# A change to a kernel

A Trainium2 kernel in raw Bass for eight cores. Each change is traced through the code before it is run; then its result is given, and at the end why.

## The inputs

From the reference program:

~~~python
D_MODEL = 1024
BATCH = 1
SEQ = 1024
DEPTH = 1
CHUNK = 64
CONV_DIM = 512
CONV_GROUPS = 8
CONV_WIDTH = 31
N_HEADS = 8
N_KV_HEADS = 2
HEAD_DIM = 64
GQA = N_HEADS // N_KV_HEADS
Q_DIM = N_HEADS * HEAD_DIM
KV_DIM = N_KV_HEADS * HEAD_DIM
MIX_DIM = CONV_DIM + Q_DIM
IN_DIM = 2 * CONV_DIM + Q_DIM + 2 * KV_DIM
WINDOW = 128
WINDOW_CHUNKS = WINDOW // CHUNK
BAND = WINDOW_CHUNKS * CHUNK
D_FF = 2816
N_SUB = 3
RES_WEIGHTS = (0.5, 1.0, 0.5)
EPS = 1e-6
NEG_INF = -1e30
kernel_name = "hymba_conformer_swa_sink_alibi_macaron"
_drawn_inputs = setup_inputs
def setup_inputs(seed: int = 0) -> dict:
    key = jax.random.key(seed)
    ks = jax.random.split(key, 20)
    f32 = jnp.float32
    def nrm(k, shape, fan_in):
        return jax.random.normal(k, shape, f32) * (fan_in ** -0.5)
    return {
        "x": jax.random.normal(ks[0], (BATCH, SEQ, D_MODEL), f32),
        "c": jax.random.normal(ks[1], (BATCH, D_MODEL), f32),
        "ada_w": nrm(ks[2], (DEPTH, D_MODEL, 3 * N_SUB * D_MODEL), D_MODEL),
        "ada_b": 0.01 * jax.random.normal(ks[3], (DEPTH, 3 * N_SUB * D_MODEL), f32),
        "norm_pre": 1.0 + 0.01 * jax.random.normal(ks[4], (DEPTH, N_SUB, D_MODEL), f32),
        "norm_post": 1.0 + 0.01 * jax.random.normal(ks[5], (DEPTH, N_SUB, D_MODEL), f32),
        "ffn1_w_gate": nrm(ks[6], (DEPTH, D_MODEL, D_FF), D_MODEL),
        "ffn1_w_up": nrm(ks[7], (DEPTH, D_MODEL, D_FF), D_MODEL),
        "ffn1_w_down": nrm(ks[8], (DEPTH, D_FF, D_MODEL), D_FF),
        "ffn2_w_gate": nrm(ks[9], (DEPTH, D_MODEL, D_FF), D_MODEL),
        "ffn2_w_up": nrm(ks[10], (DEPTH, D_MODEL, D_FF), D_MODEL),
        "ffn2_w_down": nrm(ks[11], (DEPTH, D_FF, D_MODEL), D_FF),
        "mix_w_in": nrm(ks[12], (DEPTH, D_MODEL, IN_DIM), D_MODEL),
        "conv_w": nrm(ks[13], (DEPTH, CONV_WIDTH, 1, CONV_DIM), CONV_WIDTH),
        "conv_b": 0.01 * jax.random.normal(ks[14], (DEPTH, CONV_DIM), f32),
        "conv_ln_g": 1.0 + 0.01 * jax.random.normal(ks[15], (DEPTH, CONV_DIM), f32),
        "conv_ln_b": 0.01 * jax.random.normal(ks[16], (DEPTH, CONV_DIM), f32),
        "attn_sinks": jax.random.normal(ks[17], (DEPTH, N_HEADS), f32),
        "mix_w_out": nrm(ks[18], (DEPTH, MIX_DIM, D_MODEL), MIX_DIM),
    }
def setup_inputs(seed=0):
    import zlib
    import numpy as np
    out = dict(_drawn_inputs(seed))
    spreads = {}
    factors = {'ada_b': 4.024,
     'norm_pre': 7.872,
     'norm_post': 8.0,
     'conv_b': 64.0,
     'conv_ln_g': 64.0,
     'conv_ln_b': 64.0,
     'attn_sinks': 8.0}
    for name, (base, spread) in spreads.items():
        noise = np.random.default_rng([zlib.crc32(name.encode()), seed]).standard_normal(out[name].shape)
        drawn = base * np.exp(spread * noise) if base else spread * noise
        out[name] = __import__('jax').numpy.asarray(drawn.astype(out[name].dtype))
    for name, factor in factors.items():
        out[name] = (out[name] * factor).astype(out[name].dtype)
    return out
~~~

## The kernel

This version passes the check below. Parts that the changes do not touch are left out, as marked.

~~~python
import numpy as np
import concourse.bass as bass
import concourse.mybir as mybir
from contextlib import ExitStack
from itertools import islice
from concourse.bass_utils import run_bass_kernel_spmd
F32, F32R = mybir.dt.float32, mybir.dt.float32r
ALU, ACT, AX = mybir.AluOpType, mybir.ActivationFunctionType, mybir.AxisListType
N_CORES = 8
P = 128
SEQ, D = 1024, 1024
KT = D // P
OWN = SEQ // N_CORES
CH = 64
HALO = CH
FF = 2816
NF = FF // P
NU = FF // (2 * P)
CONV, TAPS = 512, 31
CT = CONV // P
NH, HD = 8, 64
# ... lines 22 to 25 left out
BLK = 2048
RAW = 8
WS = 5
TOK = (HALO + OWN, HALO + OWN, OWN)
# ... lines 30 to 36 left out
TILES = ([("q", 0), ("q", 1)] + [(t, j) for j in range(CT) for t in "ba"] + [("k", 0), ("v", 0)]
         + [("q", 2), ("q", 3)])
NT = len(TILES)
GLU = 2 + 2 * CT
NEAR = CH // 2
DIAGS = 19
ADA = KT // 2
ROW_MODS = {0: (0, 1, 2, 3), 5: (0, 1, 2, 3), 6: (2, 3), 7: (2, 3), 8: (0, 1, 2, 3)}
PAIR = 2 * P
def ada_blocks(*mods):
    return [("ada", ADA * m + n) for m in mods for n in range(ADA)]
# ... lines 48 to 55 stand in the diff
        return [("g2", f + 1, half) for half in range(2) if f + 1 < NU] + [("dn", 1, f)]
# ... lines 57 to 67 stand in the diff
OUT_ORDER = (2, 3, 0, 1)
# ... lines 69 to 81 stand in the diff
WEIGHTS = [b for b in STREAM if b[0] not in ("ada", "in", "out")]
WN = {b: n for n, b in enumerate(WEIGHTS)}
# ... lines 84 to 86 left out
EARLY = ("g2", 1, 0)
# ... lines 88 to 96 stand in the diff
        if b in IN_PLACE:
# ... lines 98 to 112 left out
def build_program():
# ... lines 114 to 124 left out
    def sb(name, shape, dt=F32):
        return ctx.enter_context(nc.sbuf_tensor(name, shape, dt))
    def sem(name):
        return ctx.enter_context(nc.semaphore(name))
    with ctx:
# ... lines 130 to 136 left out
        x_own, x_halo = sb("x_own_sb", [P, D]), sb("x_halo_sb", [P, D])
# ... lines 138 to 140 left out
        gate_h, yh = ybuf[:, D // 2:D], ybuf[:, 0:D // 2]
# ... lines 142 to 144 left out
        gate_b = sb("gate_b", [P, D])
# ... lines 146 to 154 left out
        hf = hf_buf[:, :].rearrange("p (n t) -> p n t", n=2)
# ... lines 156 to 170 left out
        ident, ones, fold = sb("ident", [P, P]), sb("ones", [P, P]), sb("fold", [P, P])
# ... lines 172 to 174 left out
        amul, gcol = sb("amul", [P, 3, KT]), sb("gcol", [P, 3, KT])
# ... lines 176 to 182 left out
        pgu = ctx.enter_context(nc.psum_tensor("pgu", [P, 4 * 512], F32))
        py = ctx.enter_context(nc.psum_tensor("py", [P, D], F32))
        ph = ctx.enter_context(nc.psum_tensor("ph", [P, D], F32))
        def bank(n):
            return pgu[:, n * 512:(n + 1) * 512]
        def h_view(s):
            return h[:, 0:KT * 2 * TOK[s]].rearrange("p (k c) -> p k c", k=KT)
        T = TOK[0]
# ... lines 191 to 203 left out
        s_view = sbuf_s[:, :].rearrange("p (i k) -> p i k", i=NH)
# ... lines 205 to 215 stand in the diff
        c_in, cols_in, x_in, xh_in = sem("c_in"), sem("cols_in"), sem("x_in"), sem("xh_in")
        y_out = sem("y_out")
        const_r, dist_r, iota_r, lnh_r = sem("const_r"), sem("dist_r"), sem("iota_r"), sem("lnh_r")
        c_mm, thc_r, silu_r = sem("c_mm"), sem("thc_r"), sem("silu_r")
        thcol_r, silucol_r = sem("thcol_r"), sem("silucol_r")
        row_mm, row_r, col_mm, grp_r = sem("row_mm"), sem("row_r"), sem("col_mm"), sem("grp_r")
# ... lines 222 to 228 stand in the diff
        act1_hi_r, act1_lo_r = sem("act1_hi_r"), sem("act1_lo_r")
        half_r, mean0_r = sem("half_r"), sem("mean0_r")
        gB_r, uB_r, th_r = sem("gB_r"), sem("uB_r"), sem("th_r")
        g_sum, sg_r, u_sum, a_r = sem("g_sum"), sem("sg_r"), sem("u_sum"), sem("a_r")
        th2_r, sg2_r, a2_r, a2_mm, act2_hi_r, act2_lo_r = (
            sem("th2_r"), sem("sg2_r"), sem("a2_r"), sem("a2_mm"), sem("act2_hi_r"), sem("act2_lo_r"))
        gdiag_r, gb_mm, gb_r = sem("gdiag_r"), sem("gb_mm"), sem("gb_r")
        hsq_r, hs_mm, gh_r, fold_r = sem("hsq_r"), sem("hs_mm"), sem("gh_r"), sem("fold_r")
        x1_r, x1h_r = sem("x1_r"), sem("x1h_r")
# ... lines 238 to 242 left out
        s_mm, s_r, mx_r, p_r, pn_r = sem("s_mm"), sem("s_r"), sem("mx_r"), sem("p_r"), sem("pn_r")
        pT_mm, pTa_r, pTv_r, o_mm = sem("pT_mm"), sem("pTa_r"), sem("pTv_r"), sem("o_mm")
# ... lines 245 to 248 left out
        act_self, dve_self, pool_self = sem("act_self"), sem("dve_self"), sem("pool_self")
# ... lines 250 to 270 left out
            return raw[:, slot, :], raw_in[slot], 16 * (turn + 1)
# ... lines 272 to 278 stand in the diff
            return py[:, half * 512:half * 512 + 4 * HALO]
# ... lines 280 to 292 left out
        def used(b):
            if b[0] == "gu":
                return up_mm, b[1] + 1
# ... lines 296 to 302 stand in the diff
                n = OUT_ORDER.index(b[1])
                return (py_mm, 4) if 2 * n + 2 == KT else (out_mm, 2 * n + 2)
            return proj_mm, 2 * b[1] + 2
        def split_at(b):
            return WN[b] + 1 + min(WN[b] + 1, len(HALVED))
# ... lines 308 to 314 stand in the diff
        @block.sync
        def _(sp):
            sp.dma_start(c_row[:, :], c_d).then_inc(c_in, 16)
            sp.dma_start(cols[:, :], cols_d).then_inc(cols_in, 16)
# ... lines 319 to 322 left out
            for b in STREAM:
# ... lines 324 to 330 left out
                elif old[0] == "ada":
                    sp.wait_ge(ada_used, 2 * (DVE_ADAS.index(old) + 1))
                elif old[:2] == ("dn", 0) or old[0] in ("in", "out"):
                    sp.wait_ge(*used(old))
                else:
# ... lines 336 to 346 stand in the diff
            pool.memset(ones[:, :], 1.0)
# ... lines 348 to 374 left out
        def _(a):
            one = Chain(a, act_self)
            act_fn = nc.scalar.activation
            def split_hi(b, first=0, end=BLK):
                src, landed, count = raw_at(b)
                a.wait_ge(landed, count)
                if WN[b] >= WS:
                    a.wait_ge(*used(WEIGHTS[WN[b] - WS]))
                act_fn(split_of(b)[0][:, first:end], src[:, first:end], ACT.Copy).then_inc(hi_r, 1)
# ... lines 384 to 389 left out
            def halo_sq(n, src):
                act_fn(act[:, 4 * P:8 * P], src, ACT.Square, accum_out=ssq[:, n, 1:2]).then_inc(hsq_r, 1)
            def halo_root(n):
                a.wait_ge(hs_mm, n + 1)
                act_fn(root[:, n, 1:2], halo_sum(n), ACT.Sqrt, bias=eps_col[:, :], scale=1.0 / D).then_inc(ssqh_r, 1)
            loads = iter(range(8))
            def first_copy(n):
# ... lines 397 to 399 left out
                act_fn(first_row[:, n % 2, :], first_at(n)[0], ACT.Copy).then_inc(row_r, 1)
            def first_group(half):
                a.wait_ge(row_mm, PE_ADAS.index(GROUPS[0][2 * half + 1]) + 1)
                act_fn(mod_rows[0][half], (ph[:, 512:1024], bank(3))[half], ACT.Copy).then_inc(grp_r, 1)
# ... lines 404 to 410 stand in the diff
            def half_root(k, n):
# ... lines 412 to 422 left out
            def pre_norm(s):
                for n in range(2):
# ... lines 425 to 430 stand in the diff
                    return
                n, T = 2 * s + jj, TOK[s]
                a.wait_ge(t_mm, n + 1)
                a.wait_ge(mods_r, mods_at(3 * s + 1, 2 * jj))
                if n >= 2:
                    a.wait_ge(h_lo_r, n - 1)
                for i in range(2):
                    j = 2 * jj + i
# ... lines 439 to 444 stand in the diff
                return act_fn(h2[:, j, at], src, ACT.Identity, bias=modcol[:, 3, j:j + 1], scale=amul[:, 1, j:j + 1])
            def mixer_own(jj):
                a.wait_ge(mods_r, mods_at(4))
# ... lines 448 to 459 left out
            def ffn1():
                for f in range(NF):
# ... lines 462 to 479 left out
                    act_fn(uB[:, :], up[:, T:2 * T], ACT.Copy).then_inc(uB_r, 1)
                    if f + 3 < NF:
# ... lines 482 to 487 stand in the diff
                    a.wait_ge(down_mm, NF // 2 + f - 2)
                act_fn(act2(f)[:, 0:2 * P], bank(2 + f % 2)[:, 0:2 * P], ACT.Copy).then_inc(act2_hi_r, 1)
# ... lines 490 to 501 stand in the diff
                    act_fn(th[:, :], bank(f % 2)[:, 0:2 * P], ACT.Tanh, scale=0.5).then_inc(th2_r, 1)
                    if f == GATE2:
# ... lines 504 to 506 left out
            def gate(s):
# ... lines 508 to 530 stand in the diff
            act_fn(ybuf[:, :], pgu[:, 0:D], ACT.Tanh, scale=0.5).then_inc(thc_r, 1)
# ... lines 532 to 541 left out
            h_hi(0, 3)
# ... lines 543 to 558 stand in the diff
                    a.wait_ge(u_r, j - 1)
                act_fn(th_of(j)[:, NEAR:T], bank((2 * j + 2) % 4)[:, NEAR:T], ACT.Tanh, scale=0.5).then_inc(pth_r, 1)
            def evict(ti):
# ... lines 562 to 564 left out
                if kind == "q":
                    last = act_fn(q_buf[:, :, j, :], src[:, HALO:T].rearrange("p (c t) -> p c t", c=2), ACT.Copy,
                                  scale=float(HD) ** -0.5)
# ... lines 568 to 584 left out
            def exps(kv):
                heads = slice(4 * kv, 4 * kv + 4)
                a.wait_ge(mx_r, kv + 1)
                for i in range(4 * kv, 4 * kv + 4):
# ... lines 589 to 608 stand in the diff
            for ti in range(GLU + 2, NT):
                evict(ti)
            tap_diags(DIAGS + 6, PE_TAPS)
# ... lines 612 to 628 stand in the diff
            act_fn(mix_a[:, :, :].rearrange("p g (c t) -> p c g t", c=2),
                   ph[:, 0:512].rearrange("p (c g t) -> p c g t", c=2, g=4), ACT.Copy).then_inc(o_hi_r, 1)
# ... lines 631 to 634 left out
            for ct in range(CT):
                last = act_fn(ybuf[:, 512 + P * ct:512 + P * (ct + 1)], cacc[:, ct, :], ACT.Tanh,
# ... lines 637 to 645 stand in the diff
            ffn2()
            post_norm(2)
        @block.vector
        def _(dve):
            one = Chain(dve, dve_self)
            TTo, TS, STT = nc.vector.tensor_tensor, nc.vector.tensor_scalar, nc.vector.scalar_tensor_tensor
            def split_lo(b):
                dve.wait_ge(hi_r, split_at(b))
                hi, lo = split_of(b)
                TTo(lo, raw_at(b)[0], hi.bitcast(F32), ALU.subtract).then_inc(lo_r, 1)
# ... lines 656 to 663 left out
            def ada(b, r):
                src, landed, count = raw_at(b)
# ... lines 666 to 668 left out
                half = src[:, r * D:(r + 1) * D]
# ... lines 670 to 677 left out
            def modulation(m, first, end, group=None):
                s, part, at = m // 3, m % 3, slice(first, end)
                sums = modacc[:, m, at]
                if group is not None:
                    dve.wait_ge(col_mm, ADA + group + 1)
                    c = 2 * GROUPS[group].index(("ada", ADA * m + first // 2))
                    for n in range(0, end - first, CT):
                        one(nc.vector.tensor_reduce(modacc[:, m, first + n:first + n + CT],
                                                    partial_sums(group, c + n, c + n + CT), AX.X, ALU.add))
                elif m == 0:
                    dve.wait_ge(col_mm, end // 2)
                    sums = first_at(first // 2)[1]
                else:
                    dve.wait_ge(ada_used, 2 * (DVE_ADAS.index(("ada", ADA * m + (end - 1) // 2)) + 1))
                def of(n):
                    return cols[:, n + first:n + end]
                ins = STT(modcol[:, m, at], sums, 0.5, of(ADAB + KT * m),
                          ALU.mult, ALU.add)
                if part == 1:
                    one(ins)
                    ins = STT(amul[:, s, at], modcol[:, m, at], 1.0, of(NPRE + KT * s),
                              ALU.add, ALU.mult)
                if part == 2:
                    one(ins)
                    ins = STT(gcol[:, s, at], modcol[:, m, at], RES[s], of(NPOST + KT * s), ALU.mult, ALU.mult)
                ins.then_inc(mods_r, 1)
            def gate_diag(s):
                dve.wait_ge(mods_r, mods_at(3 * s + 2))
                for j in range(KT):
                    last = TS(gate_buf[s][:, j * P:(j + 1) * P], ones[:, :], gcol[:, s, j:j + 1], None, ALU.mult)
                last.then_inc(gdiag_r, 1)
# ... lines 709 to 781 left out
            def ffn1():
                for f in range(NF):
# ... lines 784 to 789 left out
                    TTo(gs[:, :], G[:, 0:T], gB[:, :], ALU.add).then_inc(g_sum, 1)
                    if f:
# ... lines 792 to 799 stand in the diff
                        gate_diag(0)
                    dve.wait_ge(th_r, f + 1)
                    STT(sg[:, 0:T], th[:, 0:T], 1.0, gs[:, :], ALU.add, ALU.mult).then_inc(sg_r, 1)
                    dve.wait_ge(uB_r, f + 1)
                    TTo(us[:, :], up[:, 0:T], uB[:, :], ALU.add).then_inc(u_sum, 1)
                    dve.wait_ge(u_sum, f + 1)
                    dve.wait_ge(sg_r, f + 1)
# ... lines 807 to 812 stand in the diff
                at = act2(f)
                TTo(at[:, 2 * P:4 * P], bank(2 + f % 2)[:, 0:2 * P], at[:, 0:2 * P].bitcast(F32),
                    ALU.subtract).then_inc(act2_lo_r, 1)
# ... lines 816 to 829 stand in the diff
                    dve.wait_ge(sg2_r, f + 1)
# ... lines 831 to 837 left out
            def residual(s):
# ... lines 839 to 845 left out
# ... lines 846 to 856 stand in the diff
# ... lines 857 to 860 left out
            def halo_input():
                dve.wait_ge(ssqh_r, 3)
                InverseNorm(r_x, 2, 1).all()
# ... lines 864 to 869 stand in the diff
# ... lines 870 to 884 left out
            def halo_gate():
                dve.wait_ge(gh_r, 1)
                dve.wait_ge(hsq_r, 2)
                TTo(yh, ph[:, 0:512], gate_h, ALU.mult)
# ... lines 889 to 928 left out
# ... lines 929 to 941 stand in the diff
# ... lines 942 to 964 left out
            def conv_taps(count):
                for ct, tap in islice(taps, count):
                    conv_tap(ct, tap)
# ... lines 968 to 981 left out
            def weights(kv):
                heads = slice(4 * kv, 4 * kv + 4)
                dve.wait_ge(p_r, kv + 1)
                one(TTo(sm[:, DEN, heads], sm[:, SUMS, heads], sm[:, ES, heads], ALU.add))
                one(nc.vector.reciprocal(sm[:, RDEN, heads], sm[:, DEN, heads]))
                for i in range(4 * kv, 4 * kv + 4):
                    last = TS(s_view[:, i, :], s_view[:, i, :], sm[:, RDEN, i:i + 1], None, ALU.mult)
# ... lines 989 to 1013 stand in the diff
            one(TTo(ln_var[:, :], ln_var[:, :], ln_r[:, :], ALU.mult))
# ... lines 1015 to 1023 left out
            last.then_inc(laf_r, 1)
# ... lines 1025 to 1041 stand in the diff
            residual(2)
        @block.tensor
        def _(pe):
# ... lines 1045 to 1048 left out
            def transposes(s):
                T = TOK[s]
# ... lines 1051 to 1056 stand in the diff
                        last.then_inc(t_mm, 1)
# ... lines 1058 to 1063 left out
            def own_transposes():
                pe.wait_ge(gb_r, 1)
                pe.wait_ge(gh_r, 1)
# ... lines 1067 to 1072 stand in the diff
                        last.then_inc(to_mm, 1)
# ... lines 1074 to 1079 left out
            def keep_busy(dst, count):
                for _ in range(count):
                    mm(dst[:, 0:2 * P], ident[:, :], dist[:, :, :].rearrange("p c k -> p (c k)"), start=True, stop=True)
            def halo_total(n):
                pe.wait_ge(fold_r, 2)
                pe.wait_ge(hsq_r, n + 1)
                mm(halo_sum(n), fold[:, :], ssq[:, n, 1:2], start=True, stop=True).then_inc(hs_mm, 1)
            def row_part(m, blocks, tiles=range(KT)):
                for i in blocks:
                    src, landed, count = raw_at(("ada", ADA * m + i))
# ... lines 1090 to 1095 left out
            def group_mm(g, blocks):
                for i in blocks:
                    src, landed, count = raw_at(GROUPS[g][i])
                    pe.wait_ge(landed, count)
                    dst = group_dst(g, i)
                    for k in range(KT):
                        q = slice(32 * (k % 4), 32 * (k % 4) + 32)
                        last = mm(dst[q, :], silu_pad[:, k, :], src[:, k * PAIR:(k + 1) * PAIR], start=k < 4, stop=k >= 4)
                    last.then_inc(row_mm, 1)
            def group_cols(g, cols):
                for j in cols:
                    last = nc.tensor.transpose(turned_rows(g, j), mod_rows[min(g, 1)][j // CT][:, j % CT * P:(j % CT + 1) * P],
                                               ident[:, :])
# ... lines 1109 to 1116 stand in the diff
                pe.wait_ge(landed, count)
                if n >= 2:
                    pe.wait_ge(mods_r, mods_at(1, 2 * (n - 2)))
# ... lines 1120 to 1220 left out
            def own_rows(f):
                b = ("dn", 0, f // 2)
                wait_split(pe, b)
                pe.wait_ge(act1_lo_r, f + 1)
                (hi, lo), (w_h, w_l) = act1_split(f), halves(b)[f % 2]
                for n in range(2):
                    d = slice(n * 512, (n + 1) * 512)
                    mm(py[:, d], hi, w_h[:, d], start=f == 0, stop=False)
                    mm(py[:, d], hi, w_l[:, d], start=False, stop=False)
                    last = mm(py[:, d], lo, w_h[:, d], start=False, stop=f == NF - 1)
                    if f == NF - 1:
                        last.then_inc(py_mm, 1)
                if f % 2 and f < NF - 1:
                    last.then_inc(down_mm, 1)
# ... lines 1235 to 1250 left out
            def gate_part(s, parts):
# ... lines 1252 to 1258 stand in the diff
            def ffn1():
                for f in range(2, NF):
# ... lines 1261 to 1265 left out
                    if f > 2:
                        own_rows(f - 2)
# ... lines 1268 to 1275 stand in the diff
                    pe.wait_ge(act2_lo_r, f - 1)
# ... lines 1277 to 1279 left out
            def ffn2():
                hv = h_view(2)
                for f in range(NU):
                    if f >= 2:
                        pe.wait_ge(a2_r, f - 1)
                    for half in range(2):
# ... lines 1286 to 1288 left out
                        wait_split(pe, b)
# ... lines 1290 to 1298 stand in the diff
                                pe.wait_ge(h_lo_r, 4 + 1)
                            for k, i in tiles:
                                last = mm(bank(f % 2), hv[:, k, OWN:2 * OWN], hi[:, i, :], start=False, stop=k == KT - 1)
# ... lines 1302 to 1310 stand in the diff
                        gate(2)
# ... lines 1312 to 1319 left out
            ffn1()
# ... lines 1321 to 1336 stand in the diff
                pe.wait_ge(landed, count)
                w = src[:, (ti % 2) * D:(ti % 2 + 1) * D]
                at = slice({"q": HALO, "a": NEAR, "b": NEAR}.get(TILES[ti][0], 0), T)
                for k in tiles:
                    last = mm(bank(ti % 4)[:, at], w[:, k * P:(k + 1) * P], h2[:, k, at], start=k == 0, stop=k == KT - 1)
                if k == KT - 1:
                    last.then_inc(proj_mm, 1)
            def tile(ti):
                if ti >= 4:
                    kind, j = TILES[ti - 4]
                    if kind == "b":
                        pe.wait_ge(pth_r, j + 1)
                    elif kind == "a":
                        pe.wait_ge(u_r, j + 1)
                    else:
                        pe.wait_ge(kvq_r, j + 1 if kind == "q" else 3)
                part(ti, range(KT))
# ... lines 1354 to 1360 left out
            def out_rows(*kts):
                src, landed, count = raw_at(("out", kts[0] // 2))
# ... lines 1363 to 1365 left out
                for n in range(2):
# ... lines 1367 to 1370 left out
                    if kt == CT - 1:
                        last.then_inc(py_mm, 1)
                if kt != CT - 1:
                    last.then_inc(out_mm, 2)
# ... lines 1375 to 1385 stand in the diff
                tile(ti)
# ... lines 1387 to 1391 left out
            for kv in range(2):
                rows = slice(kv * HD, (kv + 1) * HD)
                for c in range(2):
                    for g in range(2):
                        i = 2 * c + g
                        last = mm(bank(kv)[:, i * P:(i + 1) * P],
                                  q_buf[rows, c, 2 * g:2 * g + 2, :].rearrange("p g t -> p (g t)"),
# ... lines 1399 to 1418 stand in the diff
                    at = (4 * kv + 2 * c) * P
# ... lines 1420 to 1438 stand in the diff
def kernel(x, c, ada_w, ada_b, norm_pre, norm_post, ffn1_w_gate, ffn1_w_up, ffn1_w_down,
# ... lines 1440 to 1459 left out
    both = np.stack([arr(w)[0].reshape(2, KT // 2, P, NU, 2 * P) for w in (ffn2_w_gate, ffn2_w_up)], axis=4)
# ... lines 1461 to 1468 left out
        at = starts[kind](j)
# ... lines 1470 to 1473 left out
        at = [kt * P] if kt < CT else [CONV + (kt - 4) * HD, CONV + kt * HD]
# ... lines 1475 to 1493 left out
~~~

## The check

Each version is built for the chip and then run in the instruction-level simulator with its race detector on. The run must end, and the outputs must be finite and agree with the reference within bounds. A version can fail by a data race, a semaphore race, a deadlock, NaN or inf, wrong values, a read of memory that it has not written, or a refusal by the build. The simulator fills memory that was never written with NaN and refuses most reads of bytes that still belong to an earlier tile.

## Change 1, to the kernel above

~~~diff
--- before.py
+++ after.py
@@ -48,8 +48,6 @@
 def spread(blocks, steps):
     return [[b for n, b in enumerate(blocks) if n * steps // len(blocks) == i] for i in range(steps)]
 def unit_down(f):
-    if f < 3:
-        return [("dn", 0, 0)] if f == 2 else []
     return [("dn", 0, f // 2)] if f % 2 else []
 def unit_blocks(w, f):
     if w:
@@ -57,11 +55,11 @@
     todo = [("gu", f + 3)] if f + 3 < NF else []
     return todo if f else [("gu", 2)] + todo
 INPUT_BY = ("SSSV", "SVSS")
-GATE2 = 6
+GATE2 = 7
 ADA2 = ada_blocks(6, 7)
 ADA0 = ada_blocks(0, 1)
 LATE = ADA2[4:6]
-ADA1_UNITS = (2, 4, 5, 6, 8, 9, 10, 12, 13, 14, 16, 18, NF - 2, NF - 1)
+ADA1_UNITS = (3, 4, 5, 6, 8, 9, 10, 12, 13, 14, 16, 18, NF - 2, NF - 1)
 ADA1 = [[b for b, u in zip(ada_blocks(2, 3) + ADA2[0:2] + ada_blocks(4), ADA1_UNITS) if u == f] for f in range(NF)]
 GATE1, GATE_2 = ada_blocks(5), ada_blocks(8)
 CONV_DVE, CONV_PE = (0, 1, 2), (3,)
@@ -69,13 +67,13 @@
 PE_TAPS = TAPS * len(CONV_PE)
 POOL_DIAG = [n % 5 in (1, 3) if n < DIAGS else n % 4 == 1 for n in range(PE_TAPS)]
 GROUPS = [GATE1, ADA2[2:4] + ADA2[6:8], GATE_2]
-MIX = [*GROUPS[0], ("in", 0), ("in", 1), ("g2", 0, 0), ("in", 2), ("g2", 0, 1), ("in", 3), ("g2", 1, 0), ("in", 4),
-       ("g2", 1, 1), ("in", 5), ("dn", 1, 0), ("in", 6), ("out", 2), ("out", 3), ("out", 0), ("out", 1), *LATE,
-       *GROUPS[1], *GROUPS[2]]
+MIX = [*GROUPS[0], ("in", 0), ("in", 1), ("g2", 0, 0), ("in", 2), ("g2", 0, 1), ("in", 3), ("g2", 1, 0), ("in", 4), ("in", 5),
+       ("in", 6), ("out", 2), *GROUPS[1][:2], ("out", 3), *GROUPS[1][2:], ("out", 0), LATE[0], ("out", 1), LATE[1],
+       *GROUPS[2][:2], ("g2", 1, 1), *GROUPS[2][2:], ("dn", 1, 0)]
 STREAM = [ADA0[0], ADA0[4], ("gu", 0)] + [ADA0[n] for n in (1, 5, 2, 6)] + [("gu", 1), ADA0[7], ADA0[3]]
-for unit in range(NF):
+for unit in range(NF - 1):
     STREAM += unit_down(unit) + unit_blocks(0, unit) + ADA1[unit]
-STREAM += MIX
+STREAM += ADA1[NF - 1] + unit_down(NF - 1) + MIX
 for unit in range(NU):
     STREAM += [b for b in unit_blocks(1, unit) if b not in MIX]
 AT = {b: n for n, b in enumerate(STREAM)}
@@ -88,9 +86,10 @@
 AHEAD = (EARLY, ("g2", 1, 1), ("dn", 1, 0))
 IN_PLACE = (("g2", 0, 0), ("g2", 0, 1), *AHEAD)
 DN_SLOTS = 2
-FREED = [*[("in", n) for n in range(NT // 2)], GROUPS[1][0], ("out", 2), ("out", 3), LATE[0], ("out", 0), LATE[1], ("out", 1),
-         *GROUPS[1][1:], *GROUPS[2]]
-LATER = [*GROUPS[1][1:], *GROUPS[2], *[("g2", 2, half) for half in range(2)], ("dn", 1, 1)]
+OUT_PARTS = (slice(0, 512), slice(512, 768), slice(768, D))
+FREED = [*[("in", n) for n in range(NT // 2)], *GROUPS[1], ("out", 2), ("out", 3), LATE[0], ("out", 0), LATE[1], ("out", 1),
+         *GROUPS[2]]
+LATER = [("out", 1), LATE[1], *GROUPS[2], *[("g2", 2, half) for half in range(2)], ("dn", 1, 1)]
 def raw_homes():
     home, held, oldest = {}, [[] for _ in range(RAW)], list(range(RAW))
     for b in STREAM:
@@ -205,11 +204,11 @@
         gate_buf = (ybuf, gate_b, x_halo)
         first_row = xn[:, 0:2 * PAIR].rearrange("p (i n) -> p i n", i=2)
         def turned_rows(g, j):
-            dst = (ph, py, ph)[g]
+            dst = (ph, pgu[:, D:2 * D], ph)[g]
             return dst[:, (j * P + (0, 512)[g == 0]) % D:][:, 0:P]
         def partial_sums(g, first, end):
             at = (first * P + (0, 512)[g == 0]) % D
-            parts = (ph, py, ph)[g][:, at:at + (end - first) * P].rearrange("p (j q r) -> p j q r", q=4, r=32)
+            parts = (ph, pgu[:, D:2 * D], ph)[g][:, at:at + (end - first) * P].rearrange("p (j q r) -> p j q r", q=4, r=32)
             return parts[:, :, :, 0]
         raw_in = [sem(f"raw_in{i}") for i in range(RAW)]
         early_in = [sem(f"early_in{i}") for i in range(WS)]
@@ -222,7 +221,7 @@
         ada_used, mods_r = sem("ada_used"), sem("mods_r")
         hi_r, lo_r = sem("hi_r"), sem("lo_r")
         ssq_r, ssqh_r, xhat_r, xhath_r = sem("ssq_r"), sem("ssqh_r"), sem("xhat_r"), sem("xhath_r")
-        t_mm, h_hi_r, h_lo_r = sem("t_mm"), sem("h_hi_r"), sem("h_lo_r")
+        t_mm, h_hi_r, h_lo_r, hi0_r = sem("t_mm"), sem("h_hi_r"), sem("h_lo_r"), sem("hi0_r")
         to_mm, th_mm, h2a_r, h2v_r = sem("to_mm"), sem("th_mm"), sem("h2a_r"), sem("h2v_r")
         gate_mm, up_mm, g2_mm, down_mm = sem("gate_mm"), sem("up_mm"), sem("g2_mm"), sem("down_mm")
         halo_mm, py_mm = sem("halo_mm"), sem("py_mm")
@@ -272,7 +271,7 @@
         def group_dst(g, i):
             if g == 0:
                 return (ph[:, 512:1024] if i < 2 else bank(3))[:, i % 2 * PAIR:(i % 2 + 1) * PAIR]
-            return (None, pgu, ph)[g][:, i * PAIR:(i + 1) * PAIR]
+            return (None, pgu[:, D:2 * D], ph)[g][:, i * PAIR:(i + 1) * PAIR]
         def own_bank(jj):
             return bank(jj)[:, 0:2 * OWN]
         def halo_bank(half):
@@ -296,7 +295,7 @@
             if b[0] == "g2":
                 return g2_mm, 2 * b[1] + b[2] + 1
             if b[0] == "dn" and b[1] == 0:
-                return (py_mm, 2) if 2 * b[2] + 2 == NF else (down_mm, b[2] + 1)
+                return (halo_mm, 1) if 2 * b[2] + 2 == NF else (down_mm, b[2] + 1)
             if b[0] == "dn":
                 return down_mm, NF // 2 + b[2]
             if b[0] == "out":
@@ -308,7 +307,7 @@
         def split_of(b):
             return w_hi[:, WN[b] % WS, :], w_lo[:, WN[b] % WS, :]
         def mods_at(m, j=KT - 1):
-            return {1: 2 * (j // 2) + 2, 2: 9, 3: 10, 4: 12, 5: 13, 6: 15, 7: 14 if j < CT else 16, 8: 17}[m]
+            return {1: 2 * (j // 2) + 2, 2: 9, 3: 10, 4: 12, 5: 13, 6: 15, 7: 14 if j < CT else 16, 8: 18}[m]
         def wait_split(eng, b):
             eng.wait_ge(lo_r, split_at(b))
         block = ctx.enter_context(nc.Block())
@@ -336,11 +335,10 @@
                     wait_split(sp, old)
                 dst, landed, _ = raw_at(b)
                 sp.dma_start(dst, sources[b[0]](b)).then_inc(landed, 16)
-            for n in range(2):
-                d = slice(n * D // 2, (n + 1) * D // 2)
+            for n, d in enumerate(OUT_PARTS):
                 sp.wait_ge(x1_r, 5 + n)
                 sp.dma_start(y_d[:, d], x_own[:, d]).then_inc(y_out, 16)
-            sp.wait_ge(y_out, 32)
+            sp.wait_ge(y_out, 16 * len(OUT_PARTS))
         @block.gpsimd
         def _(pool):
             one = Chain(pool, pool_self)
@@ -404,7 +402,7 @@
             def group_rows(g):
                 a.wait_ge(row_mm, PE_ADAS.index(GROUPS[g][-1]) + 1)
                 a.wait_ge(col_mm, ADA + g)
-                act_fn(x_halo[:, :], (None, pgu, ph)[g][:, 0:PAIR * len(GROUPS[g])], ACT.Copy).then_inc(grp_r, 1)
+                act_fn(x_halo[:, :], (None, pgu[:, D:2 * D], ph)[g][:, 0:PAIR * len(GROUPS[g])], ACT.Copy).then_inc(grp_r, 1)
             def load_table(fn):
                 n = next(loads)
                 act_fn(loaded[:, n:n + 1], eps_col[:, :], fn)
@@ -425,6 +423,8 @@
                     d = slice(n * 512, (n + 1) * 512)
                     a.wait_ge(x1_r, 2 * s - 1 + n)
                     act_fn(sbuf_s[:, d], x_own[:, d], ACT.Square, accum_out=half_ssq[:, 2 * s - 1, n:n + 1]).then_inc(half_r, 1)
+                    if s == 1 and n == 0:
+                        halo_root(1)
                 half_root(2 * s - 1, 2 * s)
             def h_hi(s, jj):
                 if INPUT_BY[s // 2][jj] == "V":
@@ -439,6 +439,10 @@
                     last = act_fn(hf[:, n % 2, i * T:(i + 1) * T], t_bank(s, jj)[:, i * T:(i + 1) * T], ACT.Identity,
                                   bias=modcol[:, 3 * s, j:j + 1], scale=amul[:, s, j:j + 1])
                 one(last)
+                if s == 2 and jj == 0:
+                    for i, done in enumerate((hi0_r, h_hi_r)):
+                        act_fn(h_view(s)[:, i, 0:T], hf[:, n % 2, i * T:(i + 1) * T], ACT.Copy).then_inc(done, 1)
+                    return
                 act_fn(h_view(s)[:, 2 * jj:2 * jj + 2, 0:T],
                        hf[:, n % 2, 0:2 * T].rearrange("p (i t) -> p i t", i=2), ACT.Copy).then_inc(h_hi_r, 1)
             def h2_part(j, at, src):
@@ -482,6 +486,12 @@
                         split_hi(("gu", f + 3))
                 act1_hi(NF - 1)
                 load_table(ACT.Sqrt)
+            def last_gate_diag(half):
+                a.wait_ge(mods_r, mods_at(8))
+                for j in range(half * CT, (half + 1) * CT):
+                    last = act_fn(gate_buf[2][:, j * P:(j + 1) * P], ones[:, :], ACT.Copy, scale=gcol[:, 2, j:j + 1])
+                if half:
+                    last.then_inc(gdiag_r, 1)
             def act2_hi(f):
                 a.wait_ge(a2_mm, f + 1)
                 if f >= 2:
@@ -490,12 +500,14 @@
             def ffn2():
                 for f in range(NU):
                     for n, b in enumerate(unit_blocks(1, f)):
-                        if b not in AHEAD:
+                        if b != EARLY:
                             split_hi(b)
                         if f and n == 0:
                             act2_hi(f - 1)
                     if f == 1:
                         group_rows(2)
+                    if f in (GATE2 - 2, GATE2 - 1):
+                        last_gate_diag(f - GATE2 + 2)
                     a.wait_ge(g2_mm, 2 * f + 2)
                     if f:
                         a.wait_ge(sg2_r, f)
@@ -508,23 +520,20 @@
                 a.wait_ge(gb_mm, s + 1)
                 if s:
                     a.wait_ge(x1_r, 2 * s)
-                act_fn(gate_b[:, :], (pgu[:, 0:2 * 512], None, ph[:, :])[s], ACT.Copy).then_inc(gb_r, 1)
+                act_fn(gate_b[:, :], (pgu[:, 0:2 * 512], py[:, :], ph[:, :])[s], ACT.Copy).then_inc(gb_r, 1)
             def post_norm(s):
-                if s == 0:
-                    for n in range(2):
-                        at = slice(n * HALO, (n + 1) * HALO)
-                        last = act_fn(gate_h[at, :], pgu[at, n * 512:(n + 1) * 512], ACT.Copy)
-                    last.then_inc(gh_r, 1)
-                    a.wait_ge(halo_mm, 1)
-                    halo_sq(1, ph[:, 0:512])
                 for n in range(2):
                     d = slice(n * 512, (n + 1) * 512)
                     a.wait_ge(py_mm, 2 * s + n + 1)
                     act_fn(sbuf_s[:, d], py[:, d], ACT.Square, accum_out=half_ssq[:, 2 * s, n:n + 1]).then_inc(half_r, 1)
                 half_root(2 * s, 2 * s + 1)
-                if s == 0:
-                    halo_root(1)
-                    first_group(0)
+            def halo_post_norm():
+                for n in range(2):
+                    at = slice(n * HALO, (n + 1) * HALO)
+                    last = act_fn(gate_h[at, :], pgu[at, n * 512:(n + 1) * 512], ACT.Copy)
+                last.then_inc(gh_r, 1)
+                a.wait_ge(halo_mm, 1)
+                halo_sq(1, ph[:, 0:512])
             a.wait_ge(cols_in, 16)
             act_fn(tanh_col[:, :], cols[:, CCOL:CCOL + KT], ACT.Tanh, scale=0.5).then_inc(thcol_r, 1)
             a.wait_ge(c_mm, 1)
@@ -543,16 +552,19 @@
             ffn1()
             gate(0)
             post_norm(0)
+            halo_post_norm()
             pre_norm(1)
+            first_group(0)
             first_group(1)
             mixer_own(0)
             a.wait_ge(x1h_r, 1)
             halo_sq(2, xh)
             mixer_own(2)
             halo_root(2)
+            split_hi(("g2", 0, 0))
             mixer_halo()
             load_table(ACT.Tanh)
-            split_hi(("g2", 0, 0))
+            split_hi(("g2", 0, 1))
             def gated(j):
                 a.wait_ge(proj_mm, 2 * j + 3)
                 if j >= 2:
@@ -589,20 +601,19 @@
                     act_fn(s_view[:, i, :], s_view[:, i, :], ACT.Exp, bias=sm[:, NEGM, i:i + 1],
                            accum_out=sm[:, SUMS, i:i + 1])
                 act_fn(sm[:, ES, heads], sm[:, DIFF, heads], ACT.Exp).then_inc(p_r, 1)
+            a.wait_ge(col_mm, ADA + 1)
             evict(0)
             evict(1)
             gated(0)
-            split_hi(("g2", 0, 1))
             tap_diags(0, 6)
-            split_hi(EARLY)
             gated(1)
             mixer_gate_diag()
+            split_hi(EARLY)
             gated(2)
             tap_diags(6, 12)
             gated(3)
-            split_hi(("g2", 1, 1))
             tap_diags(12, DIAGS)
-            split_hi(("dn", 1, 0))
+            gate(1)
             for ti in range(GLU, GLU + 2):
                 evict(ti)
             tap_diags(DIAGS, DIAGS + 6)
@@ -612,17 +623,17 @@
             a.wait_ge(vt_mm, 1)
             act_fn(v_tok[:, :, :], bank(2)[:, 0:256].rearrange("p (c d) -> p c d", c=2), ACT.Copy).then_inc(vt_r, 1)
             exps(0)
+            exps(1)
             a.wait_ge(tap_mm, PE_TAPS)
             for n, ct in enumerate(CONV_PE):
                 last = act_fn(cacc[:, ct, :], ph[:, P * n:P * (n + 1)], ACT.Identity, bias=convb_col[:, ct:ct + 1])
             last.then_inc(conv_a, 1)
-            exps(1)
-            load_table(ACT.Sqrt)
             def turned(kv):
                 a.wait_ge(pT_mm, kv + 1)
                 act_fn(pT[:, kv * 512:(kv + 1) * 512], bank(kv), ACT.Copy).then_inc(pTa_r, 1)
             turned(0)
             turned(1)
+            load_table(ACT.Sqrt)
             a.wait_ge(cen_r, 1)
             act_fn(ybuf[:, 0:512], cacc[:, :, :].rearrange("p c t -> p (c t)"), ACT.Square).then_inc(sq_r, 1)
             a.wait_ge(o_mm, 1)
@@ -637,9 +648,9 @@
                               bias=lnb_col[:, ct:ct + 1], scale=lng_col[:, ct:ct + 1])
             last.then_inc(lth_r, 1)
             load_table(ACT.Sqrt)
+            group_rows(1)
             post_norm(1)
             pre_norm(2)
-            group_rows(1)
             for jj in range(4):
                 h_hi(2, jj)
             load_table(ACT.Tanh)
@@ -792,8 +803,9 @@
                         act1_lo(f - 1)
                     else:
                         split_lo_half(HALVED[2], 1)
-                    for b in unit_down(f):
-                        split_lo(b)
+                    if f > 1:
+                        for b in unit_down(f):
+                            split_lo(b)
                     if f < NF - 1:
                         adas(ADA1[f])
                     if f == NF - 2:
@@ -807,6 +819,8 @@
                     if f >= 4:
                         dve.wait_ge(down_mm, f // 2 - 1)
                     STT(act1(f), us[:, :], 0.5, sg[:, 0:T], ALU.mult, ALU.mult).then_inc(a_r, 1)
+                    if f == 1:
+                        split_lo(("dn", 0, 0))
                 act1_lo(NF - 1)
             def act2_lo(f):
                 dve.wait_ge(act2_hi_r, f + 1)
@@ -816,14 +830,12 @@
             def ffn2():
                 for f in range(NU):
                     for n, b in enumerate(unit_blocks(1, f)):
-                        if b not in AHEAD:
+                        if b != EARLY:
                             split_lo(b)
                         if f and n == 0:
                             act2_lo(f - 1)
-                    if f == 2:
-                        modulation(8, 0, KT, 2)
-                    if f == GATE2 - 1:
-                        gate_diag(2)
+                    if f in (GATE2 - 4, GATE2 - 3):
+                        modulation(8, (f - GATE2 + 4) * CT, (f - GATE2 + 5) * CT, 2)
                     gate_up = bank(f % 2)
                     dve.wait_ge(th2_r, f + 1)
                     STT(sg[:, :], th[:, :], 1.0, gate_up[:, 0:2 * P], ALU.add, ALU.mult).then_inc(sg2_r, 1)
@@ -846,11 +858,11 @@
                 dve.wait_ge(ssq_r, 2 * s + 2)
                 InverseNorm(r_y, 2 * s + 1, 0, halves=2 * s).all()
                 dve.wait_ge(dve_self, at)
-                for n in range(2):
-                    d = slice(n * 512, (n + 1) * 512)
+                for d in OUT_PARTS if s == 2 else (slice(0, 512), slice(512, D)):
                     STT(x_own[:, d], xn[:, d], r_y[:, 0:1], x_own[:, d], ALU.mult, ALU.add).then_inc(x1_r, 1)
             def second_input():
                 first_half(1)
+                halo_gate()
                 dve.wait_ge(ssqh_r, 2)
                 InverseNorm(r_y, 1, 1).all()
                 dve.wait_ge(mean0_r, 2)
@@ -864,6 +876,8 @@
                 halo_hat(1)
             def third_input():
                 first_half(3)
+                modulation(6, KT // 2, KT, 1)
+                modulation(7, KT // 2, KT, 1)
                 dve.wait_ge(mean0_r, 4)
                 dve.wait_ge(ssq_r, 5)
                 InverseNorm(r_x, 4, 0, halves=3).all()
@@ -929,13 +943,13 @@
             h_lo(0, 3)
             ffn1()
             adas(ADA1[NF - 1])
-            halo_gate()
             residual(0)
             second_input()
             mixer_own()
             halo_input()
             mixer_halo()
             split_lo(("g2", 0, 0))
+            split_lo(("g2", 0, 1))
             dve.wait_ge(lnh_r, 1)
             dve.wait_ge(dist_r, 1)
             chain = [0, 0]
@@ -989,25 +1003,24 @@
                 last.then_inc(pn_r, 1)
             glu(0)
             modulation(5, 0, KT, 0)
-            conv_taps(6)
-            split_lo(("g2", 0, 1))
+            conv_taps(8)
             glu(1)
-            conv_taps(10)
-            split_lo(EARLY)
+            conv_taps(15)
             glu(2)
-            conv_taps(10)
+            conv_taps(15)
             glu(3)
-            conv_taps(50)
+            conv_taps(48)
             alibi(0)
             alibi(1)
+            weights(0)
+            conv_taps(4)
+            weights(1)
             conv_taps(TAPS * CT)
-            weights(0)
-            weights(1)
             dve.wait_ge(mean_mm, 1)
             for ct in range(CT):
                 last = STT(cacc[:, ct, :], ph[:, 512:640], -1.0 / CONV, cacc[:, ct, :], ALU.mult, ALU.add)
             last.then_inc(cen_r, 1)
-            split_lo(("g2", 1, 1))
+            split_lo(EARLY)
             dve.wait_ge(lroot_r, 1)
             TS(ln_var[:, :], ph[:, 640:768], 1.0 / CONV, EPS, ALU.mult, ALU.add)
             one(nc.vector.reciprocal(ln_r[:, :], ln_root[:, :]))
@@ -1025,17 +1038,12 @@
             dve.wait_ge(laf_r, 1)
             dve.wait_ge(lth_r, 1)
             STT(ybuf[:, 512:1024], ybuf[:, 512:1024], 1.0, ybuf[:, 0:512], ALU.add, ALU.mult).then_inc(lf_r, 1)
-            dve.wait_ge(gb_mm, 2)
-            nc.vector.tensor_copy(gate_b[:, :], pgu[:, 1024:2048]).then_inc(gb_r, 1)
-            split_lo(("dn", 1, 0))
             adas(LATE)
             residual(1)
             third_input()
             h_full(2, 1)
             h_lo(2, 0)
             h_lo(2, 1)
-            modulation(6, KT // 2, KT, 1)
-            modulation(7, KT // 2, KT, 1)
             h_lo(2, 2)
             h_lo(2, 3)
             ffn2()
@@ -1051,6 +1059,8 @@
                 for j in range(KT):
                     if j % CT == 0:
                         pe.wait_ge(xhat_r, 4 + j // CT if s else 1)
+                    if s and j == CT:
+                        pe.wait_ge(mods_r, mods_at(7))
                     at = (j % 2 + 1) * T
                     last = nc.tensor.transpose(t_bank(s, j // 2)[:, at - OWN:at], hat_own[s][:, j * P:(j + 1) * P], ident[:, :])
                     if s == 2 and j % 2:
@@ -1067,6 +1077,8 @@
                 for j in range(KT):
                     if j % CT == 0:
                         pe.wait_ge(xhat_r, 2 + j // CT)
+                    if j == 6:
+                        pe.wait_ge(grp_r, 2)
                     last = nc.tensor.transpose(own_bank(j // 2)[:, j % 2 * OWN:(j % 2 + 1) * OWN],
                                                hat_own[1][:, j * P:(j + 1) * P], ident[:, :])
                     if j % 2:
@@ -1109,8 +1121,6 @@
                 return last
             def group_down(g):
                 pe.wait_ge(grp_r, g + 2)
-                if g == 1:
-                    pe.wait_ge(x1_r, 3)
                 group_cols(g, range(2 * len(GROUPS[g]))).then_inc(col_mm, 1)
             def first_rows(n):
                 src, landed, count = raw_at(ADA0[n])
@@ -1252,7 +1262,7 @@
                 pe.wait_ge(gdiag_r, s + 1)
                 for n in range(2 * parts[0], 2 * parts[-1] + 2):
                     d = slice(n * P, (n + 1) * P)
-                    last = nc.tensor.transpose((pgu, pgu[:, 1024:2048], ph)[s][:, d], gate_buf[s][:, d], ident[:, :])
+                    last = nc.tensor.transpose((pgu, py, ph)[s][:, d], gate_buf[s][:, d], ident[:, :])
                 return last
             def gate(s):
                 gate_part(s, range(4)).then_inc(gb_mm, 1)
@@ -1268,8 +1278,8 @@
                 own_rows(NF - 2)
                 pe.wait_ge(u_sum, NF - 1)
                 gate(0)
+                own_rows(NF - 1)
                 halo_rows(NF - 2)
-                own_rows(NF - 1)
             def act_rows(f):
                 pe.wait_ge(a2_r, f + 1)
                 if f >= 2:
@@ -1290,9 +1300,11 @@
                         hi, lo = (x.rearrange("p (k n) -> p k n", k=KT // 2) for x in split_of(b))
                         for jj in range(2 * half, 2 * half + 2):
                             tiles = [(k, k - half * KT // 2) for k in (2 * jj, 2 * jj + 1)]
-                            if f == 0:
-                                pe.wait_ge(*((h_lo_r, 4 + jj + 1) if jj else (h_hi_r, "".join(INPUT_BY)[:5].count("S"))))
+                            if f == 0 and jj:
+                                pe.wait_ge(h_lo_r, 4 + jj + 1)
                             for k, i in tiles:
+                                if f == 0 and jj == 0:
+                                    pe.wait_ge(*((h_hi_r, "".join(INPUT_BY)[:5].count("S")) if k else (hi0_r, 1)))
                                 mm(bank(f % 2), hv[:, k, 0:OWN], hi[:, i, :], start=k == 0, stop=False)
                                 mm(bank(f % 2), hv[:, k, 0:OWN], lo[:, i, :], start=False, stop=False)
                             if f == 0 and jj == 0:
@@ -1302,9 +1314,6 @@
                         last.then_inc(g2_mm, 1)
                     if f:
                         down2(f - 1)
-                    else:
-                        pe.wait_ge(mods_r, mods_at(7))
-                        group_mm(2, range(2, 4))
                     if f == 1:
                         group_down(2)
                     if f == GATE2:
@@ -1321,16 +1330,7 @@
             group_mm(0, range(0, 1))
             halo_total(1)
             group_mm(0, range(1, 4))
-            pe.wait_ge(grp_r, 1)
-            group_cols(0, range(0, 4))
-            pe.wait_ge(gb_r, 1)
-            pe.wait_ge(gh_r, 1)
-            keep_busy(bank(0), 1)
-            pe.wait_ge(grp_r, 2)
-            pe.wait_ge(x1_r, 1)
-            group_cols(0, range(4, 8)).then_inc(col_mm, 1)
             own_transposes()
-            halo_total(2)
             def part(ti, tiles):
                 b = ("in", ti // 2)
                 src, landed, count = raw_at(b)
@@ -1375,11 +1375,18 @@
             for jj in range(KT // 2):
                 pe.wait_ge((h2a_r, h2v_r)[jj % 2], jj // 2 + 1)
                 part(0, range(2 * jj, 2 * jj + 2))
+                if jj == 0:
+                    halo_total(2)
+            part(1, range(0, 2))
             halo_transposes()
-            tile(1)
+            part(1, range(2, KT))
+            group_cols(0, range(KT)).then_inc(col_mm, 1)
             pe.wait_ge(h2a_r, 3)
             pe.wait_ge(h2v_r, 3)
-            for ti in range(2, GLU + 2):
+            for ti in range(2, GLU):
+                tile(ti)
+            gate_part(1, range(0, 4)).then_inc(gb_mm, 1)
+            for ti in range(GLU, GLU + 2):
                 tile(ti)
             conv(0, 12)
             for ti in range(GLU + 2, NT):
@@ -1399,20 +1406,21 @@
                                   k_buf[rows, c * CH:c * CH + P], start=True, stop=True)
                 last.then_inc(s_mm, 1)
             conv(12, TAPS)
+            def turn_weights(kv):
+                pe.wait_ge(pn_r, kv + 1)
+                for i in range(4):
+                    last = nc.tensor.transpose(bank(kv)[:, i * P:(i + 1) * P], s_view[:, 4 * kv + i, :], ident[:, :])
+                last.then_inc(pT_mm, 1)
             pe.wait_ge(vt_r, 1)
-            gate_part(1, range(0, 4)).then_inc(gb_mm, 1)
+            group_mm(1, range(0, 2))
+            turn_weights(0)
+            group_mm(1, range(2, 3))
+            turn_weights(1)
             pe.wait_ge(conv_a, 1)
             pe.wait_ge(conv_v, len(CONV_DVE))
             for ct in range(CT):
                 last = mm(ph[:, 512:640], ones[:, :], cacc[:, ct, :], start=ct == 0, stop=ct == CT - 1)
             last.then_inc(mean_mm, 1)
-            def turn_weights(kv):
-                pe.wait_ge(pn_r, kv + 1)
-                for i in range(4):
-                    last = nc.tensor.transpose(bank(kv)[:, i * P:(i + 1) * P], s_view[:, 4 * kv + i, :], ident[:, :])
-                last.then_inc(pT_mm, 1)
-            turn_weights(0)
-            turn_weights(1)
             for kv in range(2):
                 pe.wait_ge(pTa_r, kv + 1)
                 for c in range(2):
@@ -1420,19 +1428,17 @@
                     last = mm(ph[kv * HD:(kv + 1) * HD, 256 * c:256 * (c + 1)],
                               v_tok[:, c, kv * HD:(kv + 1) * HD], pT[:, at:at + 2 * P], start=True, stop=True)
             last.then_inc(o_mm, 1)
+            group_mm(1, range(3, 4))
             pe.wait_ge(sq_r, 1)
             for ct in range(CT):
                 last = mm(ph[:, 640:768], ones[:, :], ybuf[:, P * ct:P * (ct + 1)], start=ct == 0, stop=ct == CT - 1)
             last.then_inc(var_mm, 1)
-            group_mm(1, range(0, 1))
+            pe.wait_ge(gb_r, 2)
             for kt in (*range(CT, KT, 2), *range(0, CT, 2)):
                 out_rows(kt, kt + 1)
-            group_mm(1, range(1, 4))
-            group_mm(2, range(0, 2))
-            pe.wait_ge(gb_r, 2)
-            pe.wait_ge(grp_r, 3)
+            group_down(1)
+            group_mm(2, range(0, 4))
             transposes(2)
-            group_down(1)
             ffn2()
     return nc
 _PROGRAM = {}
~~~

### Trace

1. The diff, in order.
   - `unit_down` moves `("dn",0,0)` to unit 1. `GATE2` becomes 7 and the first ADA1 unit becomes 3. `MIX`, `STREAM` and `FREED` are reordered, and `LATER` gets other members.
   - `OUT_PARTS` cuts the output into three.
   - Group 1's PSUM moves from pgu/py to `pgu[:, D:2*D]` (banks 2, 3). Gate 1 moves to `py`, and its copy moves to ScalarE.
   - New semaphore `hi0_r`; `used` for the last dn; `mods_at(8)` becomes 18.
   - ScalarE: `last_gate_diag`, `halo_post_norm`, the place of `halo_root(1)`, split order, a `col_mm` wait.
   - VectorE: `split_lo` order, split `modulation(8)`, `halo_gate`, conv and weights order.
   - TensorE: order of group matmuls, transposes, `halo_total(2)` and `gate_part(1)`, with new waits.

2. Weight order. Units give gu0, gu1, gu2, gu3, dn0 (WN 4), gu4 (5), gu5, dn1 (7), gu6, gu7 (9). Does VectorE split dn0 in turn? The new `if f == 1: split_lo(("dn", 0, 0))` stands at the end of trip 1, and `if f > 1` guards the other call. The line splitting gu4 on VectorE is left out; a split at trip 2 would agree with WN. On ScalarE gu7 now waits for `used(dn0)`, `down_mm` 1. TensorE gives it in `own_rows(1)`, run at f=3, which needs `act1_lo` of unit 1 but nothing from gu7. No cycle.

3. Tail of the weights: dn8=28, gu20=29, gu21=30, dn9=31, dn(0,10)=32, then g2 00..11 = 33..36 and dn(1,0)=37. ScalarE splits 33, 34, EARLY 35, then 36 and 37 in `ffn2` trip 0 with `b != EARLY`. VectorE has the same order. The last needs `used(("dn",0,10))` = `(halo_mm, 1)`. TensorE now runs `own_rows(NF-1)` before `halo_rows(NF-2)`, so the halo rows read that block last and the changed count is the right one.

4. Raw loads. Can SP block on an out block needed to free its own slot? If LATER takes FREED slots in order after in0..in6, out1 waits on GROUPS[1][0], LATE[1] on GROUPS[1][1], and G2 on the remaining G1 blocks, out2 and out3. TensorE runs `group_mm(1, 0:2)` right after `vt_r`, block 2 between the two `turn_weights`, and block 3 after `o_mm`, all before `out_rows`. None of them needs out1 or LATE. `raw_homes`' body is left out, but the orders agree.

5. `mods_r` numbering. 5 gives 13, LATE's first half of 7 gives 14, 6's second half 15, 7's second half 16. `modulation(8)` now runs at f=3 and f=4, giving 17 and 18, as `mods_at(8)` says. Its second call has first=4, block index 2, c=4, and reduces `ph[:, 512:1024]`. The ScalarE wait for 18 comes at f=5. VectorE reaches 18 early in f=4 after `col_mm` from `group_down(2)`, issued at f=1.

6. `last_gate_diag` writes `x_halo`, which also holds group 2's rows. Could TensorE still be transposing them? The count 18 follows VectorE's `col_mm` wait, hence those transposes. `gdiag_r` gets its third increment only at half 1, f=6, and TensorE's `gate(2)` is at f=7. The earlier wait also orders the reads of `ph` before its overwrite.

7. Gate 1 in `py`. `gate_part(1)` follows the waits `h2a_r` 3 and `h2v_r` 3, which end the `halo_bank` reads. ScalarE's `gate(1)` waits `gb_mm` 2 and `x1_r` 2, then overwrites `gate_b`, which is no longer being transposed. Does `out_rows` overwrite `py` under that copy? `pe.wait_ge(gb_r, 2)` now stands directly before it. The VectorE copy's removal leaves residual(1) needing `gate_b`; its `py` data itself comes after that TensorE wait, so even without the unprinted wait the copy is ordered.

8. Is there a cycle around it? ScalarE reaches `mixer_gate_diag` after gated(1); modulation(5) needs `group_cols(0)`, issued after part(1). Tiles 2 to 9 need at most kvq 2, pth 2 and u 2. Then `gate(1)` on ScalarE precedes evict(10), while TensorE has already issued the gate before tile 10. It drains.

9. Banks 2 and 3 for group 1. Tile 10 (k) used bank 2, tile 11 (v) bank 3, and v_tok used bank 2. `vt_r` comes after the last of these reads. `group_rows(1)` reads the banks, `grp_r` 3 precedes `group_down(1)`, and the turned sums stay until VectorE's moved modulations 6 and 7. transposes(2) reuses those banks from j=4 if `t_bank` follows jj, and `pe.wait_ge(mods_r, mods_at(7))` (16) closes that. Those modulations sit in `third_input`; their wait is for `group_down(1)`, earlier in TensorE's queue.

10. Group 0's cols. own_transposes at j=6 enters bank 3, which held group rows: the new `grp_r` 2 wait covers it. `group_cols(0)` overwrites all of `ph`: the low half was read by ScalarE's `halo_sq(1)` and VectorE's `halo_gate`, both before the xhat that TensorE already waited on; the high half by `first_group`. `mod_rows[0]` now lives longer. ScalarE's new `a.wait_ge(col_mm, ADA + 1)` holds back its evictions; the buffer's home is left out.

11. `halo_total(2)` now follows the first part of tile 0. Its `halo_sum` address is left out. `halo_transposes` still follow the halo inverse norm, so the result is read before `group_cols(0)`. Splitting tile 1 into `range(0,2)` and `range(2,KT)` keeps one start at k=0 and one stop at k=7 in bank 1; the transposes between go to `py`. The Trainium skill's PSUM page says a first matmul clears only its own bank's bits, so the open group survives.

12. `halo_root(1)` needs `hs_mm` 2, thus `hsq_r` 2 from `halo_post_norm`, earlier on ScalarE; residual(0), which releases the preceding `x1_r` 1, does not need the halo. VectorE's `halo_gate` waits `gh_r` and `hsq_r` 2, likewise earlier. No deadlock.

13. Attention reorder. weights(0) and weights(1) need `p_r` 1 and 2; both `exps` precede ScalarE's `tap_mm` wait. `turn_weights` use banks 0 and 1, free after the alibi. The o matmuls write `ph[:, 0:512]` after `conv_a`, so the tap sums are read.

14. `h_hi(2,0)` copies k=0 with `hi0_r`, then k=1 with `h_hi_r`. TensorE waits 1 and then 4 (three S before, plus this). `h_lo` still sees the same `h_hi_r` total, and ScalarE's queue is strict FIFO per the Trainium skill's PSUM page.

15. Output: `x1_r` reaches 5, 6, 7 for the slices 0:512, 512:768 and 768:1024; SP waits 5+n and finally 48.

16. Forecast: every bank and buffer that moved has a matching new wait. The riskiest new access is gate 1 in `py`, closed by `gb_r` 2 before `out_rows`. What remains uncertain is the unprinted homes of `mod_rows[0]` and `halo_sum`. A pass is expected.

Verdict before the run: it passes the check (chance of passing: 75 in 100).

### Result

The version passed the check.

## Why change 1 passed

A near version failed with a data race:

~~~text
PsumBankConflict: PSUM bank conflict (core 0): PE WRITE(pgu) and the earlier Activation READ(pgu) both use PSUM bank 0, partitions 0-31, and nothing orders them: the earlier instruction is Activation instruction #245 and engine PE is only synchronized with Activation instructions through #244.
Prior Instruction I-884 : ACT Activation out=[dt.float32@hf_buf_set+128:[[768, 128], [1, 128]]] in=[dt.float32@pgu_set+128:[[2048, 128], [1, 128]], dt.float32@modcol_set+49:[[72, 128], [1, 1]], dt.float32@amul_set+17:[[24, 128], [1, 1]], 0] func=ActivationFunctionType.Identity  update:S[act_self]++1
[cut]
~~~

From that version to this one:

~~~diff
--- before.py
+++ after.py
@@ -439,10 +439,9 @@
                     last = act_fn(hf[:, n % 2, i * T:(i + 1) * T], t_bank(s, jj)[:, i * T:(i + 1) * T], ACT.Identity,
                                   bias=modcol[:, 3 * s, j:j + 1], scale=amul[:, s, j:j + 1])
-                    if s == 2 and jj == 0:
-                        one(last)
-                        act_fn(h_view(s)[:, j, 0:T], hf[:, n % 2, i * T:(i + 1) * T], ACT.Copy).then_inc((hi0_r, h_hi_r)[i], 1)
+                one(last)
                 if s == 2 and jj == 0:
+                    for i, done in enumerate((hi0_r, h_hi_r)):
+                        act_fn(h_view(s)[:, i, 0:T], hf[:, n % 2, i * T:(i + 1) * T], ACT.Copy).then_inc(done, 1)
                     return
-                one(last)
                 act_fn(h_view(s)[:, 2 * jj:2 * jj + 2, 0:T],
                        hf[:, n % 2, 0:2 * T].rearrange("p (i t) -> p i t", i=2), ACT.Copy).then_inc(h_hi_r, 1)
~~~

The tightest place is `h_hi(2, 0)`. For f = 0, TensorE writes `bank(f % 2)`, which is bank 0. Besides `wait_split`, its printed gate for k = 0 is `(hi0_r, 1)`. Both Identity activations of jj = 0 read bank 0: the message's `pgu_set+128` is the second, since `modcol_set+49` is 6·8+1 and `amul_set+17` is 2·8+1, so s = 2, j = 1.

This version runs both Identity reads, then `one(last)`, and only then the copies that raise `hi0_r` and `h_hi_r`. So `hi0_r` 1 stands behind both bank-0 reads. That `one` waits for `act_self` is inferred: `Chain` is left out, but the message shows the Identity updating `act_self`.

In the near version the copy for i = 0 raised `hi0_r` inside the loop, before the second Identity. ScalarE #245, that second read, was therefore outside what TensorE had synchronized with (through #244, likely that copy). The writer is likely the first `mm(bank(f % 2), hv[:, k, 0:OWN], ...)`; the message names only PE and bank 0.

The message and the Trainium skill's PSUM page give the rule: two engines on one bank and quadrant need an order, whatever the columns. The code supplies it.

On a chip. No chip run of this version is shown, and a pass in the simulator leaves that open.

The trace in hindsight. The forecast was right. Step 14 came nearest: its count of 4 holds ("SSSVS" has four S), but it checked only the copied data, not that bank 0 is both the Identity source and TensorE's target. The reason that matters is therefore missing.

Step 16 is false in "every bank and buffer that moved has a matching new wait": group 1 in banks 2 and 3 rests on the unchanged `pe.wait_ge(vt_r, 1)`. Its "riskiest new access" in `py` missed the `hi0_r` handover.

Steps 3, 4, 7, 9, 10, 11 and 14 lean on left-out lines (`halo_rows`, `raw_homes`, `halo_transposes`, `t_bank`, `mod_rows`, `halo_sum`, `h_lo`). The pass settles those doubts for the simulator only.

To carry over. When one signal is split so that a consumer may start earlier, check that it also follows every read of the PSUM bank the consumer then writes, not only the write of the data it consumes.
